# A change to a kernel

A Trainium2 kernel in Tile. Each change is traced through the code before it is run; then its result is given, and at the end why.

## The inputs

From the reference program:

~~~python
D_MODEL = 1024
BATCH = 1
SEQ = 512
DEPTH = 1
GRID_W = 64
CTX_LEN = 256
EPS = 1e-6
MLSTM_HEADS = 4
MLSTM_DH = 128
MLSTM_W = MLSTM_HEADS * MLSTM_DH
MLSTM_GATES = 2 * 2 * MLSTM_HEADS
MLSTM_CHUNK = 128
ATTN_Q_HEADS = 8
ATTN_KV_HEADS = 2
ATTN_GROUP = ATTN_Q_HEADS // ATTN_KV_HEADS
ATTN_DH = 64
ATTN_Q_W = ATTN_Q_HEADS * ATTN_DH
ATTN_KV_W = ATTN_KV_HEADS * ATTN_DH
WINDOW = 128
ATTN_BLOCK = 128
ROPE_BASE = 10000.0
ROPE_AXIS_FREQS = ATTN_DH // 4
N_BRANCH = 2
IN_SIZES = (MLSTM_W, MLSTM_W, MLSTM_W, MLSTM_W, MLSTM_GATES,
            ATTN_Q_W, ATTN_KV_W, ATTN_KV_W, N_BRANCH * D_MODEL)
D_IN = 4 * MLSTM_W + MLSTM_GATES + ATTN_Q_W + 2 * ATTN_KV_W + N_BRANCH * D_MODEL
PEER_HEADS = 8
PEER_N_KEYS = 128
PEER_N_EXPERTS = PEER_N_KEYS * PEER_N_KEYS
PEER_KEY_DIM = 256
PEER_HALF = PEER_KEY_DIM // 2
PEER_TOPK = 16
PEER_BLOCK = 128
kernel_name = 'hybrid_mlstm_swa_peer_dit_block'
_drawn_inputs = setup_inputs
def setup_inputs(seed: int = 0) -> dict:
    key = jax.random.key(seed)
    ks = jax.random.split(key, 24)
    f32 = jnp.float32
    def nrm(k, shape, s):
        return jax.random.normal(k, shape, f32) * s
    gate_base = jnp.tile(jnp.concatenate([jnp.zeros((MLSTM_HEADS,), f32),
                                          jnp.linspace(3.0, 6.0, MLSTM_HEADS, dtype=f32)]), 2)
    return {
        'x': nrm(ks[0], (BATCH, SEQ, D_MODEL), 1.0),
        'c': nrm(ks[1], (BATCH, D_MODEL), 1.0),
        'ctx': nrm(ks[2], (BATCH, CTX_LEN, D_MODEL), 1.0),
        'c_ctx': nrm(ks[3], (D_MODEL,), 1.0),
        'w_ada': nrm(ks[4], (DEPTH, D_MODEL, 6 * D_MODEL), D_MODEL ** -0.5),
        'b_ada': nrm(ks[5], (DEPTH, 6 * D_MODEL), 0.02),
        'norm_mix_g': 1.0 + nrm(ks[6], (DEPTH, D_MODEL), 0.02),
        'norm_ffn_g': 1.0 + nrm(ks[7], (DEPTH, D_MODEL), 0.02),
        'w_in': nrm(ks[8], (DEPTH, D_MODEL, D_IN), D_MODEL ** -0.5),
        'b_mgates': gate_base + nrm(ks[9], (DEPTH, MLSTM_GATES), 0.1),
        'mlstm_norm_g': 1.0 + nrm(ks[10], (DEPTH, MLSTM_W), 0.02),
        'attn_q_norm_g': 1.0 + nrm(ks[11], (DEPTH, ATTN_DH), 0.02),
        'attn_k_norm_g': 1.0 + nrm(ks[12], (DEPTH, ATTN_DH), 0.02),
        'attn_sink': nrm(ks[13], (DEPTH, ATTN_Q_HEADS), 0.5),
        'w_branch_m': nrm(ks[14], (DEPTH, MLSTM_W, D_MODEL), MLSTM_W ** -0.5),
        'w_branch_a': nrm(ks[15], (DEPTH, ATTN_Q_W, D_MODEL), ATTN_Q_W ** -0.5),
        'w_out': nrm(ks[16], (DEPTH, D_MODEL, D_MODEL), D_MODEL ** -0.5),
        'peer_w_query': nrm(ks[17], (DEPTH, D_MODEL, PEER_HEADS * PEER_KEY_DIM), D_MODEL ** -0.5),
        'peer_sub_keys': nrm(ks[18], (DEPTH, PEER_HEADS, 2, PEER_N_KEYS, PEER_HALF), PEER_HALF ** -0.5),
        'peer_u': nrm(ks[19], (DEPTH, PEER_N_EXPERTS, D_MODEL), D_MODEL ** -0.5),
        'peer_v': nrm(ks[20], (DEPTH, PEER_N_EXPERTS, D_MODEL), 0.5),
    }
def setup_inputs(seed=0):
    import zlib
    import numpy as np
    out = dict(_drawn_inputs(seed))
    spreads = {}
    factors = {'mlstm_norm_g': 11.234,
     'attn_q_norm_g': 8.0,
     'attn_k_norm_g': 8.0,
     'attn_sink': 8.0,
     'norm_ffn_g': 4.604}
    for name, (base, spread) in spreads.items():
        noise = np.random.default_rng([zlib.crc32(name.encode()), seed]).standard_normal(out[name].shape)
        drawn = base * np.exp(spread * noise) if base else spread * noise
        out[name] = __import__('jax').numpy.asarray(drawn.astype(out[name].dtype))
    for name, factor in factors.items():
        out[name] = (out[name] * factor).astype(out[name].dtype)
    return out
~~~

## The kernel

This version passes the check below. Parts that the changes do not touch are left out, as marked.

~~~python
import math
from contextlib import ExitStack
import numpy as np
import concourse.bass as bass
import concourse.tile as tile
from concourse import mybir
import concourse._compat as _compat
def _warn_once_fixed(msg, *args, **kwargs):
    kwargs.pop("level", None)
_compat.warn_once_per_call_stack = _warn_once_fixed
_compat.log.warn_once_per_call_stack = _warn_once_fixed
try:
# ... lines 13 to 16 left out
F32 = mybir.dt.float32
F32R = mybir.dt.float32r
F16 = mybir.dt.float16
I32 = mybir.dt.int32
U32 = mybir.dt.uint32
AF = mybir.ActivationFunctionType
ALU = mybir.AluOpType
AX = mybir.AxisListType
PSUM = bass.MemoryType.PSUM
T, TC, D = 512, 256, 1024
NB, NCB = 4, 2
EPS = 1e-6
NEG = -1e30
# ... lines 30 to 36 stand in the diff
    def dump(name, t):
        if dbg is not None and name in dbg:
            nc.sync.dma_start(dbg[name], t)
    def dump2(name, pr):
        if dbg is not None and name in dbg:
            for i in range(2):
                a = pr.t[i]
                nc.sync.dma_start(dbg[name][:, 4 * i:4 * i + 4], a if a.dtype == F32 else a.bitcast(F32))
    cst = ctx.enter_context(tc.tile_pool(name="cst", bufs=1))
    def load_const(name, shape):
        t = cst.tile(shape, F32, name="c_" + name)
        nc.sync.dma_start(t, A[name])
        return t
    def split(hi, lo, src):
        S.activation(hi, src, AF.Copy)
        V.tensor_tensor(out=lo, in0=src, in1=hi.bitcast(F32), op=ALU.subtract)
    gen = ctx.enter_context(tc.tile_pool(name="gen", bufs=GEN))
    wk = ctx.enter_context(tc.tile_pool(name="wk", bufs=2))
    wp = ctx.enter_context(tc.tile_pool(name="wp", bufs=3))
    dr = ctx.enter_context(tc.tile_pool(name="dr", bufs=1, space=bass.MemoryType.DRAM))
    ps1 = ctx.enter_context(tc.tile_pool(name="ps1", bufs=6, space=PSUM))
    ps2 = ctx.enter_context(tc.tile_pool(name="ps2", bufs=1, space=PSUM))
    def ga(shape, dt, name):
        return gen.tile(shape, dt, name=name, tag="A")
    def wb(shape, dt, name):
        return wk.tile(shape, dt, name=name, tag="B", bufs=WKB)
    def pst(shape, name="ps"):
        return ps1.tile(shape, F32, name=name, tag="ps")
    class Pair:
        def __init__(self, dt, n, name):
            self.t = [ga([128, 4, n], dt, name + str(i)) for i in range(2)]
        def __getitem__(self, i):
            k = i[1]
            return self.t[k // 4][(i[0], k % 4) + tuple(i[2:])]
    mod = cst.tile([128, 48], F32, name="mod")
    modc = cst.tile([128, 16], F32, name="modc")
    ident = load_const("ident", [128, 128])
    ones = cst.tile([128, 128], F32, name="ones")
# ... lines 75 to 81 stand in the diff
        S.activation(sig, silp[i], AF.Sigmoid)
        V.tensor_tensor(out=silp[i], in0=silp[i], in1=sig, op=ALU.mult)
    xT = Pair(F32, T, "xT")
    for i in range(2):
        nc.sync.dma_start(xT.t[i], A["xT"][:, 4 * i:4 * i + 4])
    xcT = ga([128, 8, TC], F32, "xcT")
    nc.sync.dma_start(xcT, A["ctxT"])
    b_ada = load_const("b_ada", [128, 48])
    g_mix = load_const("g_mix", [128, 8])
    g_ffn = load_const("g_ffn", [128, 8])
# ... lines 92 to 102 stand in the diff
        ada(j)
    V.tensor_tensor(out=mod[:, :16], in0=mod[:, :16], in1=b_ada[:, :16], op=ALU.add)
    V.tensor_tensor(out=modc, in0=modc, in1=b_ada[:, :16], op=ALU.add)
    def scale_gain(name, sc, g):
        a = cst.tile([128, 8], F32, name=name)
        V.scalar_tensor_tensor(out=a, in0=sc, scalar=1.0, in1=g, op0=ALU.add, op1=ALU.mult)
        return a
    a1 = scale_gain("a1", mod[:, 8:16], g_mix)
    ac1 = scale_gain("ac1", modc[:, 8:16], g_mix)
    def rms_rows(src, n):
        p = pst([128, n])
        for k in range(8):
            sq = wb([128, n], F32, "sq")
            G.tensor_tensor(out=sq, in0=src[:, k], in1=src[:, k], op=ALU.mult)
            PE.matmul(p, ones, sq, start=(k == 0), stop=(k == 7))
        r = wb([128, n], F32, "rr")
        S.activation(r, p, AF.Sqrt, bias=epsc, scale=1.0 / D)
        rr = wb([128, n], F32, "rr")
        V.reciprocal(out=rr, in_=r)
        return rr
    def modulate(src, r, a, sh, hi, lo, n, hook=None):
        for k in range(8):
            t = wb([128, n], F32, "t")
            V.tensor_tensor(out=t, in0=src[:, k], in1=r, op=ALU.mult)
            h = wb([128, n], F32, "hm")
            V.tensor_scalar(h, t, a[:, k:k + 1], sh[:, k:k + 1], op0=ALU.mult, op1=ALU.add)
            split(hi[:, k], lo[:, k], h)
# ... lines 130 to 134 left out
    hchi, hclo = ga([128, 8, TC], F32R, "hchi"), ga([128, 8, TC], F32R, "hclo")
# ... lines 136 to 139 left out
    def wtiles(src, col, n):
        for kt in range(4):
            raw = wp.tile([128, 2, n], F32, name="wraw", tag="wraw", bufs=WR)
            nc.sync.dma_start(raw, src[kt * 256:(kt + 1) * 256, col:col + n].rearrange("(a p) n -> p a n", p=128))
            whi = wp.tile([128, 2, n], F32R, name="whi", tag="whi", bufs=WH)
            wlo = wp.tile([128, 2, n], F32R, name="wlo", tag="wlo", bufs=WH)
            split(whi, wlo, raw)
            yield kt, whi, wlo
    def mm3(p, sh, sl, mh, ml, first, last):
        PE.matmul(p, sh, mh, start=first, stop=False)
        PE.matmul(p, sl, mh, start=False, stop=False)
        PE.matmul(p, sh, ml, start=False, stop=last)
# ... lines 152 to 154 left out
        for kt, whi, wlo in wtiles(A["w_in"], col, n):
# ... lines 156 to 170 left out
    _, px = project(cX, 272, [], range(6))
    gk = cst.tile([128, 6, 16], F32, name="gk")
    bg = load_const("b_mgates", [128, 16])
    akv = ga([128, 6, 256], F32, "akv")
    for b in range(6):
        S.activation(akv[:, b], px[b][:, :256], AF.Copy)
        V.tensor_tensor(out=gk[:, b], in0=px[b][:, 256:272], in1=bg, op=ALU.add)
    kT = ga([128, NH, T], F32, "kT")
    ktok = ga([128, NB, NH, DH], F32, "ktok")
    kvc_ = ga([128, 2056], F32, "kvc")
    kvc = kvc_[:, 0:1024].rearrange("p (b n) -> p b n", b=NCB)
    vL = ga([128, NB, NH, 129], F32, "vL")
    vC = kvc_[:, 1024:2056].rearrange("p (b h n) -> p b h n", b=NCB, h=NH)
    pf, pt = project(cK, 512, range(4), (4, 5))
    for h in range(4):
        S.activation(kT[:, h], pf[h], AF.Copy, scale=KSCALE)
    for b in (4, 5):
        V.tensor_scalar(kvc[:, b - 4], pt[b], KSCALE, None, op0=ALU.mult)
    _, pt = project(cV, 512, [], range(6))
    V.memset(vL[:, :, :, 128:129], 1.0)
    V.memset(vC[:, :, :, 128:129], 1.0)
    for b in range(6):
        dst = vL[:, b] if b < 4 else vC[:, b - 4]
        src = pt[b].rearrange("p (h d) -> p h d", h=4)
        if b % 2:
            V.tensor_copy(dst[:, :, 0:128], src)
        else:
            S.activation(dst[:, :, 0:128], src, AF.Copy)
    for b in range(4):
        p = pst([128, 4, 128])
        for h in range(4):
            PE.transpose(p[:, h], kT[:, h, b * 128:b * 128 + 128], ident)
        V.tensor_copy(ktok[:, b], p)
# ... lines 204 to 210 stand in the diff
    V.memset(zz, 0.0)
    gv = gk.rearrange("p b (d k h) -> p b d k h", d=2, k=2)
    sg = wk.tile([128, 6, 2, 4], F32, name="sg", bufs=1)
    sg2 = wk.tile([128, 6, 2, 4], F32, name="sg2", bufs=1)
    for d in range(2):
        S.activation(sg[:, :, d], gv[:, :, d, 1], AF.Abs)
        V.tensor_copy(zz[:, :, d, 0, d * 4:d * 4 + 4], gv[:, :, d, 0])
    S.activation(sg, sg, AF.Exp, scale=-1.0)
    S.activation(sg, sg, AF.Ln, bias=1.0)
    for d in range(2):
        V.tensor_scalar(sg2[:, :, d], gv[:, :, d, 1], 0.0, None, op0=ALU.min)
        V.tensor_tensor(out=zz[:, :, d, 1, d * 4:d * 4 + 4], in0=sg2[:, :, d], in1=sg[:, :, d], op=ALU.subtract)
    rowt = ga([8, 2, 768], F32, "rowt")
    rowt2 = ga([8, 2, 768], F32, "rowt2")
    for kind in range(2):
        r = rowt[:, kind]
        for c0, c1 in ((0, 4), (4, 6)):
            p = pst([8, (c1 - c0) * 128])
            for c in range(c0, c1):
                o = p[:, (c - c0) * 128:(c - c0 + 1) * 128]
                PE.matmul(o, zz[:, fwd_order[c], 0, kind], ident, start=True, stop=False)
                PE.matmul(o, zz[:, bwd_order[c], 1, kind], rev, start=False, stop=True)
# ... lines 233 to 235 left out
    zrow = cst.tile([8, 128], F32, name="zrow")
    V.memset(zrow, 0.0)
    for c in range(6):
        s = slice(c * 128, c * 128 + 128)
        V.tensor_tensor_scan(out=cb[:, s], data0=lf[:, s], data1=zrow, initial=0.0, op0=ALU.add, op1=ALU.add)
    RR = ga([128, 768], F32, "RR")
    V.memset(RR, 0.0)
    ee, nM, il, wl = (RR[32 * i:32 * i + 8] for i in range(4))
    er = li
    V.tensor_tensor(out=er, in0=li, in1=cb, op=ALU.subtract)
    V.tensor_copy(ee, er)
    ms = cst.tile([8, 8], F32, name="ms")
    V.memset(ms[:, 0:1], 0.0)
    for c in range(6):
        s = slice(c * 128, c * 128 + 128)
        last = slice(c * 128 + 127, c * 128 + 128)
        V.tensor_tensor_scan(out=Mx[:, s], data0=er[:, s], data1=er[:, s], initial=ms[:, c:c + 1],
                             op0=ALU.max, op1=ALU.max)
        V.tensor_tensor(out=ms[:, c + 1:c + 2], in0=Mx[:, last], in1=cb[:, last], op=ALU.add)
# ... lines 255 to 262 stand in the diff
        PE.matmul(p[:, c], RR[:, c * 128:c * 128 + 128], selT, start=True, stop=True)
    V.tensor_copy(cpos, p)
    dec = cst.tile([128, 6, 2, 4], F32, name="dec")
    p = pst([128, 6, 32])
    PE.matmul(p, lastp, cpos, start=True, stop=True)
    S.activation(dec, p.rearrange("p c (d q h) -> p c d q h", d=2, q=4)[:, :, :, 2], AF.Exp)
    ct = cst.tile([128, 6, 2, 4, 4], F32, name="ct")
    cposv = cpos.rearrange("p c (d q h) -> p c d q h", d=2, q=4)
    V.tensor_copy(ct[:, 4:6, 0], cposv[:, 0:2, 0])
    V.tensor_copy(ct[:, 0:4, 0], cposv[:, 2:6, 0])
    p = pst([128, 6, 16])
    PE.matmul(p, rev, cpos[:, :, 16:32], start=True, stop=True)
    pv = p.rearrange("p c (q h) -> p c q h", q=4)
    for c in range(6):
        V.tensor_copy(ct[:, bwd_order[c], 1], pv[:, c])
    wgt = cst.tile([128, 6, 2, 4], F32, name="wgt")
    inter = cst.tile([128, 4, 2, 4], F32, name="inter")
    enm = cst.tile([128, 4, 2, 4], F32, name="enm")
    S.activation(wgt, ct[:, :, :, 3], AF.Exp)
    S.activation(inter, ct[:, 0:4, :, 2], AF.Exp)
    for d in range(2):
        V.tensor_tensor(out=enm[:, :, d], in0=ct[:, 0:4, d, 0], in1=ct[:, 0:4, d, 1], op=ALU.add)
        V.tensor_tensor(out=enm[:, :, d], in0=enm[:, :, d], in1=gv[:, 0:4, d, 0], op=ALU.subtract)
# ... lines 286 to 296 stand in the diff
    for h in range(4):
        pS = pst([128, 4, 128])
        for c in range(4):
            s = slice(c * 128, c * 128 + 128)
            PE.matmul(pS[:, c], kT[:, h, s], qT[:, h, s], start=True, stop=True)
        for d in range(2):
            pD = pst([128, 4, 128])
            for c in range(4):
                PE.matmul(pD[:, c], ct[:, c, d, 1, h:h + 1].to_broadcast([128, 128]), ident, start=True, stop=True)
            dm = wb([128, 4, 128], F32, "dm")
            V.tensor_tensor(out=dm, in0=pD, in1=mmask[:, d:d + 1].to_broadcast([128, 4, 128]), op=ALU.add)
            for c in range(4):
                S.activation(dm[:, c], dm[:, c], AF.Exp, bias=ct[:, c, d, 0, h:h + 1])
            V.tensor_tensor(out=dm, in0=pS, in1=dm, op=ALU.mult)
            order = (fwd_order, bwd_order)[d]
            Cst = None
            for i, b in enumerate(order):
                vv = vL[:, b, h] if b < 4 else vC[:, b - 4, h]
                if b < 4:
                    pN = pst([128, 2, 256])
                    s = slice(b * 128, b * 128 + 128)
                    PE.matmul(pN[:, 0, 0:129], dm[:, b], vv, start=True, stop=True)
                    PE.matmul(pN[:, 1, 0:129], qT[:, h, s], Cst, start=True, stop=True)
                    S.activation(num[d][:, b, h], pN[:, 1, 0:129], AF.Copy, scale=inter[:, b, d, h:h + 1])
                    V.tensor_tensor(out=num[d][:, b, h], in0=pN[:, 0, 0:129], in1=num[d][:, b, h], op=ALU.add)
# ... lines 322 to 324 left out
                kw = wk.tile([128, 128], F32, name="kw", tag="kw", bufs=3)
                G.tensor_scalar(kw, kk, wgt[:, b, d, h:h + 1], None, op0=ALU.mult)
                pC = pst([128, 129])
                PE.matmul(pC, kw, vv, start=True, stop=True)
                Cn = wk.tile([128, 129], F32, name="Cst", tag="Cst", bufs=3)
# ... lines 330 to 339 left out
        V.tensor_tensor(out=den[:, d], in0=den[:, d], in1=enm[:, :, d], op=ALU.max)
    V.reciprocal(out=rden, in_=den)
# ... lines 342 to 346 left out
    V.tensor_tensor(out=hs, in0=hs, in1=num[1][:, :, :, 0:128], op=ALU.add)
    sqv = num[1][:, :, :, 0:128]
    G.tensor_tensor(out=sqv, in0=hs, in1=hs, op=ALU.mult)
    ssq = wk.tile([128, 4, 4], F32, name="ssq", bufs=1)
    V.tensor_reduce(out=ssq, in_=sqv, op=ALU.add, axis=AX.X)
    S.activation(ssq, ssq, AF.Sqrt, bias=epsc, scale=1.0 / DH)
    rs = wk.tile([128, 4, 4], F32, name="rs", bufs=1)
    V.reciprocal(out=rs, in_=ssq)
    V.tensor_tensor(out=hs, in0=hs, in1=rs[:, :, :, None].to_broadcast([128, 4, 4, 128]), op=ALU.mult)
    dump("hs", hs)
    pf, _ = project(cO, 512, range(4), [])
# ... lines 358 to 367 left out
        V.scalar_tensor_tensor(out=mt, in0=p, scalar=g_m[:, h:h + 1], in1=sigo[:, h], op0=ALU.mult, op1=ALU.mult)
# ... lines 369 to 381 left out
    _, pq = project(cAQ, 512, [], range(4))
    pk = ps2.tile([128, 768], F32, name="pS2")
# ... lines 384 to 394 left out
        V.tensor_reduce(out=rq[:, 0, h0:10], in_=sq[:, h0:10], op=ALU.add, axis=AX.X)
        S.activation(rq[:, 0, h0:10], rq[:, 0, h0:10], AF.Sqrt, bias=epsc, scale=1.0 / 64)
        V.reciprocal(out=rq[:, 1, h0:10], in_=rq[:, 0, h0:10])
        V.tensor_tensor(out=tt, in0=tt, in1=rq[:, 1, h0:10, None].to_broadcast([128, nh, 64]), op=ALU.mult)
        V.tensor_tensor(out=tt, in0=tt, in1=gain.rearrange("p (h d) -> p h d", h=10)[:, h0:10], op=ALU.mult)
# ... lines 400 to 419 left out
    for g in range(2):
# ... lines 421 to 423 left out
        for o in (a, z):
            V.tensor_tensor(out=kst[g][o, 1], in0=pk[a], in1=kst[g][a, 0].bitcast(F32), op=ALU.subtract)
    ahi, alo = ga([128, NB, 4, 128], F32R, "ahi"), ga([128, NB, 4, 128], F32R, "alo")
    for n in range(4):
        lat = [b for b in (n - 1, n, n + 1) if 0 <= b < 4]
        kb = [4, 5] + lat
        nk = len(kb)
        nl = len(lat) * 128
        po = pst([128, 4, 128])
        Pp = {}
        mx = wk.tile([128, 4, 8], F32, name="mx", tag="mx")
        for h in range(8):
            g, j = h // 4, h % 4
            ps = ps2.tile([128, 1024], F32, name="pS2")
            q = qst[g][:, n, j]
            for c in range(2):
                kk = kst[g][:, c]
                PE.matmul(ps[:, 256:512], q, kk[:, 512:768], start=(c == 0), stop=(c == 1))
                PE.matmul(ps[:, 512:512 + nl], q, kk[:, lat[0] * 128:lat[0] * 128 + nl], start=(c == 0), stop=(c == 1))
            sm = wb([128, 640], F32, "sm")
            so, si, mk = sm[:, 0:nk * 128], ps[:, 256:256 + nk * 128], amask[:, 0:nk * 128]
            if n == 0:
                so, si = (x.rearrange("p (a b) -> p a b", a=2) for x in (so, si))
                mk = amask[:, 0:640].rearrange("p (a b) -> p a b", b=128)
                mk = bass.AP(tensor=mk.tensor, offset=mk.offset, ap=[list(mk.ap[0]), [384, 2], [1, 256]])
            V.tensor_tensor_reduce(out=so, in0=si, in1=mk, scale=1.0, scalar=sink[:, h:h + 1],
                                   op0=ALU.add, op1=ALU.max, accum_out=mx[:, 0, h:h + 1])
            V.tensor_scalar(mx[:, 1, h:h + 1], mx[:, 0, h:h + 1], -1.0, None, op0=ALU.mult)
            S.activation(sm[:, 0:nk * 128], sm[:, 0:nk * 128], AF.Exp, bias=mx[:, 1, h:h + 1],
                         accum_out=mx[:, 2, h:h + 1])
            Pp[h] = sm
        V.tensor_tensor(out=mx[:, 3], in0=sink, in1=mx[:, 0], op=ALU.subtract)
        S.activation(mx[:, 3], mx[:, 3], AF.Exp)
# ... lines 457 to 463 stand in the diff
                pp = pst([128, 4, 128])
                for j in range(4):
                    PE.transpose(pp[:, j], Pp[4 * g + j][:, i * 128:i * 128 + 128], ident)
                pt_ = wb([128, 4, 128], F32, "pTs")
                if (i + g) % 2:
                    V.tensor_copy(pt_, pp)
                else:
                    S.activation(pt_, pp, AF.Copy)
                pts.append(pt_)
            for g in range(2):
                PE.matmul(po[64 * g:64 * g + 64], akv[:, blk, 128 + 64 * g:192 + 64 * g], pts[g],
# ... lines 475 to 483 stand in the diff
        sgs = []
        for br in range(2):
            gm = wp.tile([128, 8, 128], F32, name="wraw", tag="wraw", bufs=WR)
            col = cG + br * 1024 + n * 128
            nc.sync.dma_start(gm, A["w_in"][:, col:col + 128].rearrange("(a p) n -> p a n", p=128))
            whi = wp.tile([128, 8, 128], F32R, name="whi", tag="whi", bufs=WH)
            wlo = wp.tile([128, 8, 128], F32R, name="wlo", tag="wlo", bufs=WH)
            split(whi, wlo, gm)
            p = pst([128, T])
            for k in range(8):
                mm3(p, whi[:, k], wlo[:, k], hhi[:, k], hlo[:, k], k == 0, k == 7)
            s_ = wb([128, T], F32, "sgm")
            S.activation(s_, p, AF.Sigmoid)
            sgs.append(s_)
        wbr = wp.tile([128, 2, 4, 128], F32, name="wraw", tag="wraw", bufs=WR)
        for br, nm in ((0, "w_bm"), (1, "w_ba")):
            nc.sync.dma_start(wbr[:, br], A[nm][:, n * 128:n * 128 + 128].rearrange("(a p) n -> p a n", p=128))
        whi = wp.tile([128, 2, 4, 128], F32R, name="whi", tag="whi", bufs=WH)
        wlo = wp.tile([128, 2, 4, 128], F32R, name="wlo", tag="wlo", bufs=WH)
        split(whi, wlo, wbr)
        pz = []
        for br, (ah, al) in enumerate(((mhi, mlo), (ahi, alo))):
            p = pst([128, T])
            for k in range(4):
# ... lines 508 to 511 left out
                mm3(p, whi[:, br, k], wlo[:, br, k], mh, ml, k == 0, k == 3)
            pz.append(p)
        z0 = wb([128, T], F32, "sgm")
        V.tensor_tensor(out=sgs[0], in0=pz[0], in1=sgs[0], op=ALU.mult)
        V.tensor_tensor(out=sgs[1], in0=pz[1], in1=sgs[1], op=ALU.mult)
        G.tensor_tensor(out=z0, in0=sgs[0], in1=sgs[1], op=ALU.add)
        split(zh[n // 4][:, n % 4], zl[n // 4][:, n % 4], z0)
    g1 = mod[:, 16:24]
    x1T = Pair(F32, T, "x1T")
    for n in range(8):
        wo = wp.tile([128, 8, 128], F32, name="wraw", tag="wraw", bufs=WR)
        nc.sync.dma_start(wo, A["w_out"][:, n * 128:n * 128 + 128].rearrange("(a p) n -> p a n", p=128))
        whi = wp.tile([128, 8, 128], F32R, name="whi", tag="whi", bufs=WH)
        wlo = wp.tile([128, 8, 128], F32R, name="wlo", tag="wlo", bufs=WH)
        split(whi, wlo, wo)
        p = pst([128, T])
        for k in range(8):
            mm3(p, whi[:, k], wlo[:, k], zh[k // 4][:, k % 4], zl[k // 4][:, k % 4], k == 0, k == 7)
        xr = wb([128, T], F32, "xr")
        nc.sync.dma_start(xr, A["xT"][:, n])
        V.scalar_tensor_tensor(out=x1T[:, n], in0=p, scalar=g1[:, n:n + 1], in1=xr, op0=ALU.mult, op1=ALU.add)
    dump2("x1T", x1T)
    a2 = scale_gain("a2", mod[:, 32:40], g_ffn)
    rl = rms_rows(x1T, T)
    h2hi, h2lo = Pair(F32R, T, "h2hi"), Pair(F32R, T, "h2lo")
    TS = SB * 128
    TD = T - TS
    if SB:
        tokh = ga([128, 2, D], F32, "tokh")
    def to_tok(k, h):
        if SB:
            p = pst([128, 128])
            PE.transpose(p, h[:, 0:128], ident)
            V.tensor_copy(tokh[:, 0, k * 128:k * 128 + 128], p)
# ... lines 546 to 552 stand in the diff
            p = pst([128, 4, 128])
            for k in range(4):
# ... lines 555 to 567 stand in the diff
        sk = wk.tile([128, 128], F32, name="sk", tag="sk")
        nc.sync.dma_start(sk, A["subkT"][hp])
        whi = wp.tile([128, 8, 128], F32R, name="whi", tag="whi", bufs=WH)
        wlo = wp.tile([128, 8, 128], F32R, name="wlo", tag="wlo", bufs=WH)
        split(whi, wlo, wq)
        p = pst([128, T])
        for k in range(8):
            mm3(p, whi[:, k], wlo[:, k], h2hi[:, k], h2lo[:, k], k == 0, k == 7)
        qs = wb([128, T], F32, "qs")
        S.activation(qs, p, AF.Copy)
        p = pst([128, 4, 128])
        for b in range(4):
# ... lines 580 to 640 stand in the diff
            if b == 0:
                dump("pick", pk_)
        return
    gtiles = {}
    def gather(src, idx, s):
        if s % 2 == 0:
            gtiles[0] = ga([128, 2, D], F32, "gath")
        t = gtiles[0][:, s % 2]
        G.indirect_dma_start(out=t, out_offset=None, in_=src,
                             in_offset=bass.IndirectOffsetOnAxis(ap=idx[:, s:s + 1], axis=0))
        return t
    if SB:
        pick = choose(0)
        fi = wb([128, 2, 128], F32, "fi")
        idx = wk.tile([128, 2, 128], I32, name="idx", bufs=1)
        V.scalar_tensor_tensor(out=fi[:, 0], in0=pick[:, 0], scalar=128.0, in1=pick[:, 1], op0=ALU.mult, op1=ALU.add)
        V.scalar_tensor_tensor(out=fi[:, 1], in0=pick[:, 1], scalar=128.0, in1=pick[:, 0], op0=ALU.mult, op1=ALU.add)
        V.tensor_copy(idx, fi)
        gw = wk.tile([128, 2, 128], F32, name="gw", bufs=1)
        V.tensor_copy(gw[:, 1], pick[:, 2])
        urows = A["u"]
        vrows = A["v"].rearrange("a b d -> (a b) d")
        for s in range(128):
            t = gather(urows, idx[:, 0], s)
            V.tensor_tensor_reduce(out=t, in0=t, in1=tokh[:, 0], scale=1.0, scalar=0.0,
                                   op0=ALU.mult, op1=ALU.add, accum_out=gw[:, 0, s:s + 1])
        S.activation(gw[:, 0], gw[:, 0], AF.Gelu_apprx_tanh)
        V.tensor_tensor(out=gw[:, 0], in0=gw[:, 0], in1=gw[:, 1], op=ALU.mult)
        for s in range(128):
            t = gather(vrows, idx[:, 1], s)
            if s == 0:
                V.tensor_scalar(tokh[:, 1], t, gw[:, 0, 0:1], None, op0=ALU.mult)
            else:
# ... lines 674 to 710 stand in the diff
                                 AF.Copy, scale=1.0 / 16384.0)
# ... lines 712 to 749 stand in the diff
        for b in range(4 - SB):
# ... lines 751 to 757 stand in the diff
            src = tokh[:, 1, d_] if b < SB else accs[b - SB][c]
            y = wb([128, 512], F32, "y")
            V.tensor_tensor(out=y, in0=src, in1=g2r[:, d_], op=ALU.mult)
            xr = wb([128, 512], F32, "xr")
            nc.sync.dma_start(xr, x1d[:, b, d_])
            V.tensor_tensor(out=y, in0=y, in1=xr, op=ALU.add)
            nc.sync.dma_start(out[b * 128:b * 128 + 128, d_], y)
def rope_tables():
    rows = T // 64
    row = np.repeat(np.arange(rows), 64).astype(np.float32)
    col = np.tile(np.arange(64), rows).astype(np.float32)
    inv = (np.float32(10000.0) ** (-np.arange(16, dtype=np.float32) / np.float32(16))).astype(np.float32)
    ang = np.concatenate([row[:, None] * inv, col[:, None] * inv], axis=-1).astype(np.float32)
    t = np.stack([np.cos(ang), np.sin(ang)], 1).astype(np.float32)
    return np.ascontiguousarray(t.reshape(4, 128, 2, 32).transpose(1, 0, 2, 3))
# ... lines 773 to 800 stand in the diff
    ct = np.ascontiguousarray
    f = {}
    f["xT"] = ct(a["x"][0].T.reshape(8, 128, T).transpose(1, 0, 2))
    f["ctxT"] = ct(a["ctx"][0].T.reshape(8, 128, TC).transpose(1, 0, 2))
    f["c"] = a["c"].reshape(1, D)
    f["c_ctx"] = a["c_ctx"].reshape(1, D)
    f["w_adaT"] = ct(a["w_ada"][0].T.reshape(48, 128, D))
    col = lambda v, n: ct(v.reshape(n, 128).T)
    f["b_ada"] = col(a["b_ada"][0], 48)
    f["g_mix"] = col(a["norm_mix_g"][0], 8)
    f["g_ffn"] = col(a["norm_ffn_g"][0], 8)
    f["g_mlstm"] = col(a["mlstm_norm_g"][0], 4)
    w = a["w_in"][0]
    hp = np.arange(512).reshape(2, 4, 64).transpose(1, 0, 2).reshape(-1)
    f["w_in"] = np.concatenate([w[:, 0:2048], w[:, 2064:2576][:, hp], w[:, 2576:2832], w[:, 2048:2064], w[:, 2832:]], axis=1)
    f["b_mgates"] = np.tile(a["b_mgates"][0], (128, 1))
    f["qkgain"] = np.tile(np.concatenate([np.tile(a["attn_q_norm_g"][0], 8), np.tile(a["attn_k_norm_g"][0], 2)]), (128, 1))
    f["sink"] = np.tile(a["attn_sink"][0], (128, 1))
    f["w_bm"] = a["w_branch_m"][0]
    f["w_ba"] = ct(a["w_branch_a"][0][hp])
    f["w_out"] = a["w_out"][0]
    f["w_q"] = a["peer_w_query"][0]
    f["subkT"] = ct(a["peer_sub_keys"][0].reshape(16, 128, 128).transpose(0, 2, 1))
    f["uT"] = ct(a["peer_u"][0].reshape(128, 128, 8, 128).transpose(1, 3, 2, 0))
    f["u"] = a["peer_u"][0]
    f["v"] = ct(a["peer_v"][0].reshape(128, 128, D).transpose(1, 0, 2))
    f.update(constants())
    return f
def kernel(**inputs):
# ... lines 830 to 833 left out
    A = {}
    for k, v in arrays.items():
        A[k[3:]] = nc.dram_tensor(k, v.shape, mybir.dt.from_np(v.dtype), kind="ExternalInput").ap()
# ... lines 837 to 842 left out
~~~

## The check

Each version is built for the chip and then run in the instruction-level simulator with its race detector on. The run must end, and the outputs must be finite and agree with the reference within bounds. A version can fail by a data race, a semaphore race, a deadlock, NaN or inf, wrong values, a read of memory that it has not written, or a refusal by the build. The simulator fills memory that was never written with NaN and refuses most reads of bytes that still belong to an earlier tile. Tile gives a tile its slot at its first write; tiles of one tag take their slots in the order in which the code first writes them, while other ready work may be reordered; a deadlock over slots is found when the kernel is built.

## Change 1, to the kernel above

~~~diff
--- before.py
+++ after.py
@@ -30,7 +30,8 @@
 KSCALE = 128.0 ** -0.5
 NH, DH = 4, 128
 SB = 1
-GEN, WKB, WR, WH = 14, 12, 4, 3
+N1 = 48
+GEN, WKB, WR, WH = 15, 12, 4, 3
 def body(ctx, tc, A, out, dbg=None, peer=True):
     nc = tc.nc
     V, S, G, PE = nc.vector, nc.scalar, nc.gpsimd, nc.tensor
@@ -75,7 +76,7 @@
     V.memset(ones, 1.0)
     epsc = cst.tile([128, 1], F32, name="epsc")
     V.memset(epsc, EPS)
-    silp = [wk.tile([128, D], F32, name="sil", bufs=1), ga([128, D], F32, "silc")]
+    silp = [ga([128, D], F32, "sil"), ga([128, D], F32, "silc")]
     for i, nm in enumerate(("c", "c_ctx")):
         nc.sync.dma_start(silp[i], A[nm].to_broadcast([128, D]))
         sig = ga([128, D], F32, "sig")
@@ -92,11 +93,11 @@
     def ada(j):
         w = wp.tile([128, D], F32, name="wraw", tag="wraw", bufs=WR)
         nc.sync.dma_start(w, A["w_adaT"][j])
-        junk = wk.tile([128, D], mybir.dt.bfloat16, name="junk", bufs=1)
+        junk = wb([128, D], mybir.dt.bfloat16, "junk")
         V.tensor_tensor_reduce(out=junk, in0=w, in1=silp[0], scale=1.0, scalar=0.0,
                                op0=ALU.mult, op1=ALU.add, accum_out=mod[:, j:j + 1])
         if j < 16:
-            junk2 = wk.tile([128, D], mybir.dt.bfloat16, name="junk", bufs=1)
+            junk2 = wb([128, D], mybir.dt.bfloat16, "junk")
             V.tensor_tensor_reduce(out=junk2, in0=w, in1=silp[1], scale=1.0, scalar=0.0,
                                    op0=ALU.mult, op1=ALU.add, accum_out=modc[:, j:j + 1])
     for j in range(16):
@@ -204,7 +205,9 @@
     dump("gk", gk)
     dump("vL", vL)
     dump("ktok", ktok)
-    rev = load_const("rev", [128, 128])
+    pc = ga([128, 128 + 128 + 256 + 32], F32, "pc")
+    nc.sync.dma_start(pc, A["pc"])
+    rev, lastp, mmask, selT = pc[:, 0:128], pc[:, 128:256], pc[:, 256:512].rearrange("p (d t) -> p d t", d=2), pc[:, 512:544]
     fwd_order = [4, 5, 0, 1, 2, 3]
     bwd_order = [5, 4, 3, 2, 1, 0]
     zz = wk.tile([128, 6, 2, 2, 8], F32, name="zz", bufs=1)
@@ -255,8 +258,6 @@
         V.tensor_scalar(il[:, s], Mx[:, s], -1.0, ms[:, c:c + 1], op0=ALU.mult, op1=ALU.add)
         V.tensor_scalar(wl[:, s], er[:, s], Mx[:, last], None, op0=ALU.subtract)
     V.tensor_scalar(nM, Mx, -1.0, None, op0=ALU.mult)
-    selT = load_const("sel", [128, 32])
-    lastp = load_const("lastp", [128, 128])
     cpos = wk.tile([128, 6, 32], F32, name="cpos", bufs=1)
     p = pst([128, 6, 32])
     for c in range(6):
@@ -286,11 +287,13 @@
     S.activation(enm, enm, AF.Exp)
     dump("enm", enm)
     dump("ct", ct)
+    for j in range(16, 48):
+        ada(j)
+    V.tensor_tensor(out=mod[:, 16:48], in0=mod[:, 16:48], in1=b_ada[:, 16:48], op=ALU.add)
     qT = ga([128, NH, T], F32, "qT")
     pf, _ = project(cQ, 512, range(4), [])
     for h in range(4):
         S.activation(qT[:, h], pf[h], AF.Copy)
-    mmask = load_const("mmask", [128, 2, 128])
     num = {}
     for d in range(2):
         num[d] = ga([128, NB, NH, 129], F32, "num%d" % d)
@@ -457,7 +460,7 @@
         V.tensor_tensor(out=mx[:, 2], in0=mx[:, 2], in1=mx[:, 3], op=ALU.add)
         V.reciprocal(out=mx[:, 0], in_=mx[:, 2])
         for h in range(8):
-            G.tensor_scalar(Pp[h][:, 0:nk * 128], Pp[h][:, 0:nk * 128], mx[:, 0, h:h + 1], None, op0=ALU.mult)
+            V.tensor_scalar(Pp[h][:, 0:nk * 128], Pp[h][:, 0:nk * 128], mx[:, 0, h:h + 1], None, op0=ALU.mult)
         for i, blk in enumerate(kb):
             pts = []
             for g in range(2):
@@ -475,9 +478,6 @@
                           start=(i == 0), stop=(i == nk - 1))
         split(ahi[:, n], alo[:, n], po)
     dump("ahi", ahi.bitcast(F32))
-    for j in range(16, 48):
-        ada(j)
-    V.tensor_tensor(out=mod[:, 16:48], in0=mod[:, 16:48], in1=b_ada[:, 16:48], op=ALU.add)
     zh = [ga([128, 4, T], F32R, "zhi%d" % i) for i in range(2)]
     zl = [ga([128, 4, T], F32R, "zlo%d" % i) for i in range(2)]
     for n in range(8):
@@ -546,7 +546,6 @@
     modulate(x1T, rl, a2, mod[:, 24:32], h2hi, h2lo, T, hook=to_tok)
     dump2("h2hi", h2hi)
     x1d = dr.tile([128, 4, D], F32, name="x1d")
-    g2r = ga([128, D], F32, "g2r")
     for b in range(4):
         xt = wp.tile([128, D], F32, name="wraw", tag="wraw", bufs=WR)
         for c in range(2):
@@ -555,13 +554,56 @@
                 PE.transpose(p[:, k], x1T[:, 4 * c + k, b * 128:b * 128 + 128], ident)
             V.tensor_copy(xt[:, c * 512:c * 512 + 512], p)
         nc.sync.dma_start(x1d[:, b], xt)
-    for c in range(2):
-        p = pst([128, 4, 128])
-        for k in range(4):
-            PE.matmul(p[:, k], mod[:, 40 + 4 * c + k:41 + 4 * c + k].to_broadcast([128, 128]), ident,
-                      start=True, stop=True)
-        V.tensor_copy(g2r[:, c * 512:c * 512 + 512], p)
+    iota16 = cst.tile([128, 16, 16], F16, name="iota16")
+    nc.sync.dma_start(iota16, A["iota16"])
+    iota = cst.tile([128, 128, 4], F16, name="iota")
+    nc.sync.dma_start(iota, A["iota"])
+    def top16(src, val, ids):
+        V.max(out=val[:, 0:8], in_=src)
+        V.max_index(ids[:, 0:8], val[:, 0:8], src)
+        V.match_replace(out=src, in_to_replace=val[:, 0:8], in_values=src, imm_value=-3e38)
+        V.max(out=val[:, 8:16], in_=src)
+        V.max_index(ids[:, 8:16], val[:, 8:16], src)
+    def choose(b):
+        vals, ids = cands[b]
+        idf = wb([128, 16, 16], F16, "idf")
+        V.tensor_copy(idf, ids)
+        cand = sc[b].rearrange("p (h c) n -> p h (c n)", h=8)
+        vv = vals.rearrange("p (h c) k -> p h c k", c=2)
+        G.tensor_tensor(out=cand.rearrange("p h (a b) -> p h a b", a=16),
+                        in0=vv[:, :, 0, :, None].to_broadcast([128, 8, 16, 16]),
+                        in1=vv[:, :, 1, None, :].to_broadcast([128, 8, 16, 16]), op=ALU.add)
+        top = wb([128, 8, 16], F32, "top")
+        pos = wb([128, 8, 16], U32, "pos")
+        for h in range(8):
+            top16(cand[:, h], top[:, h], pos[:, h])
+        ab = wb([128, 2, 128], U32, "ab")
+        pf_ = pos.rearrange("p h k -> p (h k)")
+        V.tensor_scalar(ab[:, 0], pf_, 4, None, op0=ALU.logical_shift_right)
+        V.tensor_scalar(ab[:, 1], pf_, 15, None, op0=ALU.bitwise_and)
+        abf = wb([128, 2, 8, 16], F16, "abf")
+        V.tensor_copy(abf.rearrange("p c h k -> p c (h k)"), ab)
+        pick = wb([128, 3, 128], F32, "pick")
+        idv = idf.rearrange("p (h c) k -> p h c k", c=2)
+        ohs = sc[b].rearrange("p h n -> p (h n)").bitcast(F16).rearrange("p (c h a k) -> p c h a k", c=2, h=8, a=16)
+        for c in range(2):
+            oh = ohs[:, c]
+            V.tensor_tensor(out=oh, in0=iota16[:, None].to_broadcast([128, 8, 16, 16]),
+                            in1=abf[:, c, :, None, :].to_broadcast([128, 8, 16, 16]), op=ALU.is_equal)
+            G.tensor_tensor(out=oh, in0=oh, in1=idv[:, :, c, :, None].to_broadcast([128, 8, 16, 16]), op=ALU.mult)
+            V.tensor_reduce(out=pick[:, c].rearrange("p (h k) -> p h k", h=8), in_=oh.rearrange("p h a k -> p h k a"),
+                            op=ALU.add, axis=AX.X)
+        sm = wk.tile([128, 2, 8], F32, name="psm", tag="psm", bufs=1)
+        ex = wb([128, 8, 16], F32, "ex")
+        V.tensor_tensor(out=ex, in0=top, in1=top[:, :, 0:1].to_broadcast([128, 8, 16]), op=ALU.subtract)
+        S.activation(ex, ex, AF.Exp)
+        V.tensor_reduce(out=sm[:, 0], in_=ex, op=ALU.add, axis=AX.X)
+        V.reciprocal(out=sm[:, 1], in_=sm[:, 0])
+        V.tensor_tensor(out=pick[:, 2].rearrange("p (h k) -> p h k", h=8), in0=ex,
+                        in1=sm[:, 1, :, None].to_broadcast([128, 8, 16]), op=ALU.mult)
+        return pick
     sc = [ga([128, 16, 128], F32, "sc%d" % b) for b in range(4)]
+    cands = [(wb([128, 16, 16], F32, "vals"), wb([128, 16, 16], U32, "ids")) for b in range(4)]
     for hp in range(16):
         wq = wp.tile([128, 8, 128], F32, name="wraw", tag="wraw", bufs=WR)
         nc.sync.dma_start(wq, A["w_q"][:, hp * 128:hp * 128 + 128].rearrange("(a p) n -> p a n", p=128))
@@ -580,61 +622,8 @@
             PE.matmul(p[:, b], qs[:, b * 128:b * 128 + 128], sk, start=True, stop=True)
         for b in range(4):
             S.activation(sc[b][:, hp], p[:, b], AF.Copy)
+            top16(sc[b][:, hp], cands[b][0][:, hp], cands[b][1][:, hp])
     dump("sc0", sc[0])
-    iota16 = load_const("iota16", [128, 16])
-    iota = cst.tile([128, 128], F16, name="iota")
-    iof = load_const("iota128", [128, 128])
-    V.tensor_copy(iota, iof)
-    def choose(b):
-        vals = wb([128, 16, 16], F32, "vals")
-        ids = wb([128, 16, 16], U32, "ids")
-        for hp in range(16):
-            s_ = sc[b][:, hp]
-            V.max(out=vals[:, hp, 0:8], in_=s_)
-            V.max_index(ids[:, hp, 0:8], vals[:, hp, 0:8], s_)
-            V.match_replace(out=s_, in_to_replace=vals[:, hp, 0:8], in_values=s_, imm_value=-3e38)
-            V.max(out=vals[:, hp, 8:16], in_=s_)
-            V.max_index(ids[:, hp, 8:16], vals[:, hp, 8:16], s_)
-        idf = wb([128, 16, 16], F32, "idf")
-        V.tensor_copy(idf, ids)
-        cand = sc[b].rearrange("p (h c) n -> p h (c n)", h=8)
-        vv = vals.rearrange("p (h c) k -> p h c k", c=2)
-        G.tensor_tensor(out=cand.rearrange("p h (a b) -> p h a b", a=16),
-                        in0=vv[:, :, 0, :, None].to_broadcast([128, 8, 16, 16]),
-                        in1=vv[:, :, 1, None, :].to_broadcast([128, 8, 16, 16]), op=ALU.add)
-        top = wb([128, 8, 16], F32, "top")
-        pos = wb([128, 8, 16], U32, "pos")
-        for h in range(8):
-            s_ = cand[:, h]
-            V.max(out=top[:, h, 0:8], in_=s_)
-            V.max_index(pos[:, h, 0:8], top[:, h, 0:8], s_)
-            V.match_replace(out=s_, in_to_replace=top[:, h, 0:8], in_values=s_, imm_value=-3e38)
-            V.max(out=top[:, h, 8:16], in_=s_)
-            V.max_index(pos[:, h, 8:16], top[:, h, 8:16], s_)
-        ab = wb([128, 2, 128], U32, "ab")
-        pf_ = pos.rearrange("p h k -> p (h k)")
-        V.tensor_scalar(ab[:, 0], pf_, 4, None, op0=ALU.logical_shift_right)
-        V.tensor_scalar(ab[:, 1], pf_, 15, None, op0=ALU.bitwise_and)
-        abf = wb([128, 2, 128], F32, "abf")
-        V.tensor_copy(abf, ab)
-        pick = wb([128, 3, 128], F32, "pick")
-        idv = idf.rearrange("p (h c) k -> p h c k", c=2)
-        for c in range(2):
-            oh = sc[b].rearrange("p h n -> p (h n)").rearrange("p (q a) -> p q a", a=16)
-            V.tensor_tensor(out=oh, in0=iota16[:, None, :].to_broadcast([128, 128, 16]),
-                            in1=abf[:, c, :, None].to_broadcast([128, 128, 16]), op=ALU.is_equal)
-            oh4 = oh.rearrange("p (h k) a -> p h k a", h=8)
-            G.tensor_tensor(out=oh4, in0=oh4, in1=idv[:, :, c, None, :].to_broadcast([128, 8, 16, 16]), op=ALU.mult)
-            V.tensor_reduce(out=pick[:, c], in_=oh, op=ALU.add, axis=AX.X)
-        sm = wk.tile([128, 2, 8], F32, name="psm", tag="psm", bufs=1)
-        ex = wb([128, 8, 16], F32, "ex")
-        V.tensor_tensor(out=ex, in0=top, in1=top[:, :, 0:1].to_broadcast([128, 8, 16]), op=ALU.subtract)
-        S.activation(ex, ex, AF.Exp)
-        V.tensor_reduce(out=sm[:, 0], in_=ex, op=ALU.add, axis=AX.X)
-        V.reciprocal(out=sm[:, 1], in_=sm[:, 0])
-        V.tensor_tensor(out=pick[:, 2].rearrange("p (h k) -> p h k", h=8), in0=ex,
-                        in1=sm[:, 1, :, None].to_broadcast([128, 8, 16]), op=ALU.mult)
-        return pick
     if not peer:
         for b in range(4):
             pk_ = choose(b)
@@ -674,37 +663,37 @@
                 V.scalar_tensor_tensor(out=tokh[:, 1], in0=t, scalar=gw[:, 0, s:s + 1], in1=tokh[:, 1],
                                        op0=ALU.mult, op1=ALU.add)
     NGR, GS = 32, 4
-    ohp = ctx.enter_context(tc.tile_pool(name="ohp", bufs=3))
     Gd = dr.tile([NGR, 128, TD, GS], F32, name="Gd")
-    pT = ga([128, 4, 128 * (4 - SB)], F32, "pT")
+    pT16 = ga([128, 4, 128 * (4 - SB)], F16, "pT16")
     for b in range(SB, 4):
         pick = choose(b)
         p = pst([128, 3, 128])
         for c in range(3):
             PE.transpose(p[:, c], pick[:, c], ident)
         s_ = slice((b - SB) * 128, (b - SB) * 128 + 128)
-        V.tensor_copy(pT[:, 0:2, s_], p[:, 0:2])
+        S.activation(pT16[:, 0:2, s_], p[:, 0:2], AF.Copy)
         gs = wk.tile([128, 128], F32, name="gs", tag="gs", bufs=1)
         S.activation(gs, p[:, 2], AF.Copy, scale=16384.0)
-        g16 = wk.tile([128, 128], F16, name="g16", tag="g16", bufs=1)
-        V.tensor_copy(g16, gs)
-        V.tensor_copy(pT[:, 2, s_], g16)
-        V.tensor_tensor(out=pT[:, 3, s_], in0=gs, in1=pT[:, 2, s_], op=ALU.subtract)
+        V.tensor_copy(pT16[:, 2, s_], gs)
+        V.tensor_tensor(out=pT16[:, 3, s_], in0=gs, in1=pT16[:, 2, s_], op=ALU.subtract)
         for tg in range(4):
             stg = [ga([128, 16, 32, GS], F32, "stg%d" % i) for i in range(2)]
             t0 = (b - SB) * 128 + tg * 32
             for tp in range(4):
                 p = ps2.tile([128, 8, 128], F32, name="pS2")
+                ts_ = t0 + tp * 8
+                bc = lambda c: pT16[:, c, ts_:ts_ + 8].rearrange("p (u t) -> p u t", u=2)[:, :, None, :].to_broadcast([128, 2, 128, 4])
+                io = iota[:, None].to_broadcast([128, 2, 128, 4])
+                oa = wb([128, 2, 128, 4], F16, "oa")
+                ob = [wb([128, 2, 128, 4], F16, "ob%d" % i) for i in range(3)]
+                V.tensor_tensor(out=oa, in0=io, in1=bc(0), op=ALU.is_equal)
+                V.tensor_tensor(out=ob[0], in0=io, in1=bc(1), op=ALU.is_equal)
+                for c in range(2):
+                    V.tensor_tensor(out=ob[1 + c], in0=ob[0], in1=bc(2 + c), op=ALU.mult)
                 for ti in range(8):
-                    t = t0 + tp * 8 + ti
-                    oa = ohp.tile([128, 128], F16, name="oa")
-                    ob = ohp.tile([128, 2, 128], F16, name="ob")
-                    V.tensor_scalar(oa, iota, pT[:, 0, t:t + 1], None, op0=ALU.is_equal)
                     for c in range(2):
-                        V.tensor_scalar(ob[:, c], iota, pT[:, 1, t:t + 1], pT[:, 2 + c, t:t + 1],
-                                        op0=ALU.is_equal, op1=ALU.mult)
-                    PE.matmul(p[:, ti], oa, ob[:, 0], start=True, stop=False)
-                    PE.matmul(p[:, ti], oa, ob[:, 1], start=False, stop=True)
+                        PE.matmul(p[:, ti], oa[:, ti // 4, :, ti % 4], ob[1 + c][:, ti // 4, :, ti % 4],
+                                  start=(c == 0), stop=(c == 1))
                 for i in range(2):
                     S.activation(stg[i][:, :, tp * 8:tp * 8 + 8],
                                  p[:, :, i * 64:i * 64 + 64].rearrange("p t (g i) -> p g t i", g=16),
@@ -712,38 +701,30 @@
             for i in range(2):
                 nc.sync.dma_start(Gd[i * 16:i * 16 + 16, :, t0:t0 + 32].rearrange("g p t i -> p g (t i)"),
                                   stg[i].rearrange("p g t i -> p g (t i)"))
-    Sd = dr.tile([NGR, 128, GS, TD], F32, name="Sd")
-    for i2 in range(128):
-        if i2 % GS == 0:
-            St = ga([128, GS, TD], F32, "St")
-        ur = wp.tile([128, 8, 128], F32, name="wraw", tag="wraw", bufs=WR)
-        nc.sync.dma_start(ur, A["uT"][i2])
-        uh = wp.tile([128, 8, 128], F32R, name="whi", tag="whi", bufs=WH)
-        ul = wp.tile([128, 8, 128], F32R, name="wlo", tag="wlo", bufs=WH)
-        S.activation(uh, ur, AF.Copy)
-        (V if i2 % 3 == 0 else G).tensor_tensor(out=ul, in0=ur, in1=uh.bitcast(F32), op=ALU.subtract)
-        p = pst([128, TD])
+    Sd = dr.tile([N1 // GS, 128, GS, TD], F32, name="Sd")
+    state = {}
+    def halves(src, i2):
+        raw = wp.tile([128, 1024], F32, name="wraw", tag="wraw", bufs=WR)
+        nc.sync.dma_start(raw, src)
+        hi = wp.tile([128, 1024], F32R, name="whi", tag="whi", bufs=WH)
+        lo = wp.tile([128, 1024], F32R, name="wlo", tag="wlo", bufs=WH)
+        S.activation(hi, raw, AF.Copy)
+        (V if i2 % 3 == 0 else G).tensor_tensor(out=lo, in0=raw, in1=hi.bitcast(F32), op=ALU.subtract)
+        return hi, lo
+    def u_part(i2, p, dst):
+        uh, ul = halves(A["uT"][i2].rearrange("p k n -> p (k n)"), i2)
         for k in range(8):
-            mm3(p, uh[:, k], ul[:, k], h2hi[:, k, TS:], h2lo[:, k, TS:], k == 0, k == 7)
-        S.activation(St[:, i2 % GS], p, AF.Gelu_apprx_tanh)
-        if i2 % GS == GS - 1:
-            nc.scalar.dma_start(Sd[i2 // GS], St)
-    accs = [[pst([128, 512], "acc") for _ in range(2)] for _ in range(4 - SB)]
-    for i2 in range(128):
+            s_ = slice(k * 128, k * 128 + 128)
+            mm3(p, uh[:, s_], ul[:, s_], h2hi[:, k, TS:], h2lo[:, k, TS:], k == 0, k == 7)
+        S.activation(dst, p, AF.Gelu_apprx_tanh)
+    def v_part(i2, act):
         gi = i2 % GS
         if gi == 0:
-            Gt = ga([128, TD, GS], F32, "Gt")
-            nc.sync.dma_start(Gt, Gd[i2 // GS])
-            St = ga([128, GS, TD], F32, "St")
-            nc.sync.dma_start(St, Sd[i2 // GS])
-        vr = wp.tile([128, 1024], F32, name="wraw", tag="wraw", bufs=WR)
-        nc.sync.dma_start(vr, A["v"][i2])
-        vh = wp.tile([128, 1024], F32R, name="whi", tag="whi", bufs=WH)
-        vl = wp.tile([128, 1024], F32R, name="wlo", tag="wlo", bufs=WH)
-        S.activation(vh, vr, AF.Copy)
-        (V if i2 % 3 == 0 else G).tensor_tensor(out=vl, in0=vr, in1=vh.bitcast(F32), op=ALU.subtract)
+            state["G"] = ga([128, TD, GS], F32, "Gt")
+            nc.sync.dma_start(state["G"], Gd[i2 // GS])
+        vh, vl = halves(A["v"][i2], i2 + 1)
         w = wb([128, TD], F32, "w")
-        V.tensor_tensor(out=w, in0=St[:, gi], in1=Gt[:, :, gi], op=ALU.mult)
+        V.tensor_tensor(out=w, in0=act, in1=state["G"][:, :, gi], op=ALU.mult)
         wh = wb([128, TD], F32R, "wh")
         wl_ = wb([128, TD], F32R, "wl")
         split(wh, wl_, w)
@@ -751,7 +732,32 @@
             s_ = slice(b * 128, b * 128 + 128)
             for c in range(2):
                 d_ = slice(c * 512, c * 512 + 512)
-                mm3(accs[b][c], wh[:, s_], wl_[:, s_], vh[:, d_], vl[:, d_], i2 == 0, i2 == 127)
+                mm3(accs[b][c], wh[:, s_], wl_[:, s_], vh[:, d_], vl[:, d_], i2 == N1 % 128, i2 == (N1 - 1) % 128)
+    for i2 in range(N1):
+        if i2 % GS == 0:
+            St = ga([128, GS, TD], F32, "St")
+        u_part(i2, pst([128, TD]), St[:, i2 % GS])
+        if i2 % GS == GS - 1:
+            nc.scalar.dma_start(Sd[i2 // GS], St)
+    accs = [[pst([128, 512], "acc") for _ in range(2)] for _ in range(4 - SB)]
+    for i2 in range(N1, 128):
+        if i2 % 2 == 0:
+            p2 = ps2.tile([128, 2, 512], F32, name="pS2")
+        a_ = wb([128, TD], F32, "act")
+        u_part(i2, p2[:, i2 % 2, :TD], a_)
+        v_part(i2, a_)
+    for i2 in range(N1):
+        if i2 % GS == 0:
+            St = ga([128, GS, TD], F32, "St")
+            nc.sync.dma_start(St, Sd[i2 // GS])
+        v_part(i2, St[:, i2 % GS])
+    g2r = ga([128, D], F32, "g2r")
+    for c in range(2):
+        p = pst([128, 4, 128])
+        for k in range(4):
+            PE.matmul(p[:, k], mod[:, 40 + 4 * c + k:41 + 4 * c + k].to_broadcast([128, 128]), ident,
+                      start=True, stop=True)
+        V.tensor_copy(g2r[:, c * 512:c * 512 + 512], p)
     for b in range(4):
         for c in range(2):
             d_ = slice(c * 512, c * 512 + 512)
@@ -773,28 +779,25 @@
 def constants():
     c = {}
     c["ident"] = np.eye(128, dtype=np.float32)
-    c["rev"] = np.ascontiguousarray(np.eye(128, dtype=np.float32)[::-1])
     sel = np.zeros((128, 32), np.float32)
     for d in range(2):
         for q in range(4):
             for h in range(4):
                 sel[q * 32 + d * 4 + h, d * 16 + q * 4 + h] = 1
-    c["sel"] = sel
     lastp = np.zeros((128, 128), np.float32)
     lastp[127] = 1
-    c["lastp"] = lastp
     i = np.arange(128)
     mm = np.zeros((128, 2, 128), np.float32)
     mm[:, 0][i[:, None] > i[None, :]] = NEG
     mm[:, 1][i[:, None] < i[None, :]] = NEG
-    c["mmask"] = mm
+    c["pc"] = np.concatenate([np.eye(128, dtype=np.float32)[::-1], lastp, mm.reshape(128, 256), sel], axis=1)
     am = np.zeros((128, 640), np.float32)
     am[:, 256:384][i[None, :] < i[:, None]] = NEG
     am[:, 512:640][i[None, :] > i[:, None]] = NEG
     c["amask"] = am
     c["rope"] = rope_tables()
-    c["iota16"] = np.tile(np.arange(16, dtype=np.float32), (128, 1))
-    c["iota128"] = np.tile(np.arange(128, dtype=np.float32), (128, 1))
+    c["iota16"] = np.tile(np.repeat(np.arange(16, dtype=np.float16), 16).reshape(16, 16), (128, 1, 1))
+    c["iota"] = np.tile(np.repeat(np.arange(128, dtype=np.float16), 4).reshape(128, 4), (128, 1, 1))
     return c
 def layout(inputs):
     a = {k: np.asarray(v) for k, v in inputs.items()}
~~~

### Trace

1. Hunks in order.
 - `GEN` 14 to 15 (tag "A"); `N1 = 48` added.
 - `sil` moves from a `wk` slot to tag "A".
 - `junk` moves to tag "B" (12 slots).
 - `rev`, `lastp`, `mmask`, `selT` become slices of one tag "A" tile `pc`; three constant loads are removed.
 - `ada(16..47)` and the `b_ada` add for `mod[:, 16:48]` move ahead of `qT`.
 - The `Pp` scaling goes from `G` to `V`.
 - The early `g2r` block is removed.
 - `choose` uses F16 one-hots and reads `cands`, eight tag "B" tiles filled in the `hp` loop by `top16`.
 - `pT` becomes the F16 `pT16`; one-hots are built eight tokens at a time in tag "B"; pool `ohp` goes.
 - `Sd` shrinks to 12 groups; the u and v passes are fused for `i2` 48..127; `accs` (six `pst` tiles), `p2` in `ps2`.
 - `g2r` is built after the expert loops with two `pst` tiles.
 - Constants are repacked: `pc`, `iota16`, `iota`.

2. SBUF space. The largest tag "A" tile is `[128, NB, NH, 129]` F32, 8256 bytes, so one more slot adds 8256. Freed: `sil` 4096, `junk` 2048, `ohp` 3 x (256 + 512) = 2304, `g16` 256, and old constants 512 + 128 + 512 + 1024 + 64 + 256 + 512 = 3008. Added constants: 512 + 1024 = 1536. Net: 8256 + 1536 - 11712 = -1920 bytes. The largest tag "B" tile remains `sm` at 2560, above the new 2048-byte ones. The footprint shrinks.

3. `pc` layout. Columns are 128 + 128 + 256 + 32 = 544. The host concatenates rev, lastp, mm reshaped to 256, and sel, in that order. The slices 0:128, 128:256, 256:512, 512:544 match, and the load precedes the first reader, the matmul with `rev`.

4. Tag "A" around the gates. Does holding `sil`, `silc` and `pc` longer exhaust 15 slots? At `RR`: four for `hhi`/`hlo` (taking these as two pairs; their allocation is left out), akv, kT, ktok, kvc, vL (5), pc, sil, silc, rowt, rowt2, RR. That is 4 + 5 + 6 = 15. `hchi`/`hclo` had their last use in the `cV` projection, as `cQ` takes no context blocks. `qT` follows `ada`, after which `sil` and `silc` release; `rowt` and `RR` release by `cpos`. The printed lines fit exactly.

5. Gate values. `mod[:, 16:48]` is written by `ada` and biased before `g1`, `a2`, `mod[:, 24:32]` and `g2r` read it. `b_ada` is loaded early in `cst`. Earlier readers touch only `mod[:, :16]`.

6. `cands` in tag "B". Eight slots are held, with `qs` rotating in the other four. `choose(0)` takes idf (9), then `vals` and `ids` of block 0 release after `cand` and `idf`, leaving 6 + idf; top, pos, ab, abf and pick bring 12, and `pos` also releases after `ab`. `ex` follows release of idf, ab and abf. No cycle. Later blocks hold fewer.

7. One-hot in `choose`. `sc[b]` is 2048 F32, or 4096 F16 = 2 x 8 x 16 x 16, so the view is exact, and the candidate scores in it are dead after `pos`. `oh` is ordered (h, a, k): `iota16[a, k]` = a, `abf` varies over h and k, and `idv[:, :, c, :, None]` varies over h and a. The reduction over a after `p h k a` yields the key id, at most 127, exact in F16.

8. Expert one-hots. `iota` is `[128, 128, 4]` with value equal to the middle index; `bc(c)` takes 8 tokens as 2 x 4, broadcast to `[128, 2, 128, 4]`. Token `ti` reads `[:, ti // 4, :, ti % 4]`, the matching token. `pT16` rows 2 and 3 are the high and low weight halves. The product `ob[0] * bc(2 + c)` equals the former is_equal-then-multiply. Both matmul operands are F16 in SBUF. In `p [128, 8, 128]` each token opens and closes its group before the next, so a cleared bit in a shared bank harms no open sum.

9. Fused loop, PSUM flags. `p2` is `[128, 2, 512]`, one bank per half; each `u_part` group stays in its own bank. The first accumulation trip is `i2 = 48`, where `i2 == N1 % 128` gives start; a middle trip, 100, sets neither flag; after 127 come 0..47, and `i2 == 47` gives stop. Each acc owns a bank, so `start` clears only its own. `Gt` reloads at 48, 52, ..., 124, 0, ..., 44, aligned with `gi == 0`. `Sd` has 48 // 4 = 12 groups, indices 0..11 written before they are read back.

10. PSUM slots. `ps1` has `bufs=6`, and `pst` gives every tile `tag="ps"` whatever its name. `accs` is 2 x (4 - 1) = 6 tiles, first written at `i2 = 48` and accumulated through 47. They take all six slots; the fused loop's scores use `ps2`, and the third loop allocates nothing in `ps1`.

11. Then `g2r`: `p = pst([128, 4, 128])`, written by `PE.matmul(p[:, k], ...)`. Which slot can it take? By the tag's order of first writes, `p` follows the six `accs`, so an `acc` must release. An `acc` is last read by `src = tokh[:, 1, d_] if b < SB else accs[b - SB][c]` in `V.tensor_tensor(out=y, in0=src, in1=g2r[:, d_], ...)`. No earlier line copies an `acc` out.

12. That read needs `g2r[:, d_]`, which is written only by `V.tensor_copy(g2r[:, c * 512:c * 512 + 512], p)`. For c = 0: `p` waits for an `acc` to release; the `acc` waits for its multiply; the multiply waits for `g2r[:, 0:512]`; that waits for `p`. For d_ = 512:1024 the same holds with the second `p`. The tile with b = 0 reads `tokh` and frees no PSUM slot. Could reordering put `p` earlier? The matmul reads only `mod` and `ident`, ready long before, but a tag's tiles take slots in code order, so it stays behind the accs. In the earlier version the `g2r` block stood before the accs, where slots rotated freely.

13. Forecast. The SBUF, indexing and flag checks close. The slot cycle in steps 11 and 12 holds for every schedule and is met when the kernel is built, before any value is computed. A deadlock over tag "ps" is expected.

Verdict before the run: it deadlocks (chance of passing: 4 in 100).

### Result

The version deadlocked.

~~~text
DeadlockException: Deadlock detected!
Tile ps_16161 (needed by I-16162, InstMatmult from kernel.py::758) is waiting for a slot of tag 'ps' (without tag= or offset=, a tile's tag is its name) of pool 'ps1' (bufs=6); all of that tag's slots are held by acc_9626, acc_9627, acc_9628, acc_9629, acc_9630, acc_9631.
If the tiles on a line above must be live at the same time, raise bufs= for their tag or give some of them another tag.
  line 841, in kernel: with tile.TileContext(nc) as tc:
~~~

## Trying a fix

Steps 11 and 12 found this fault: ps_16161 is the first `p` of the moved `g2r` block, and acc_9626 to acc_9631 hold all six slots of 'ps'. The repair must give `p` PSUM outside that tag; `pS2`, idle after the fused loop, keeps the late block.

~~~diff
--- before.py
+++ after.py
@@ -754,5 +754,5 @@
     g2r = ga([128, D], F32, "g2r")
     for c in range(2):
-        p = pst([128, 4, 128])
+        p = ps2.tile([128, 4, 128], F32, name="pS2")
         for k in range(4):
             PE.matmul(p[:, k], mod[:, 40 + 4 * c + k:41 + 4 * c + k].to_broadcast([128, 128]), ident,
~~~

The last `p2` releases after the activation of trip 127, so the first new `pS2` tile needs no `acc` released. The second waits only for the first copy into `g2r`. Each tile is 2048 bytes per partition, within the existing 4096-byte slot, so PSUM stays at 6 + 2 banks, and SBUF is unchanged. The remaining risk is a fault in the fused loop or the F16 one-hots that the build failure kept from running; the trace's arithmetic there looks sound. Chance of passing: 88 in 100.

The patched version passed the check.

The run confirms that `p` outside tag `ps` lets the build finish, and that the fused loop, the F16 one-hots and the flags pass together; no run tested them alone, and the patched version was not run on a chip. The patch cures the fault for the check. Little is given up: both `g2r` tiles share one slot, so the second waits for the first copy. That the repair must give `p` PSUM outside tag `ps` is too strict: the block put back ahead of `accs`, where it stood before the change, would not stand behind them either, though no run tried that.

## Why change 1 failed

The rule that decides is Tile's slot rule, printed under The check: tiles of one tag are first written in code order, so a later tile cannot overtake the accumulators that hold the slots. `pst` puts every tile under one tag whatever its name.

Before the change, the `g2r` block stood ahead of `accs`, where `ps` slots still rotated, so its copies were done before the accumulators took them.

On a chip. The build stops while the instructions are being ordered, so no program exists and nothing reaches a chip.

The trace in hindsight. Steps 10 to 12 decided it. Step 4 is false in one point: `silc` is `silp[1]`, which `ada` reads only under `if j < 16:`, so it releases after the early `ada(15)` and is not held to `RR`. By the step's own list the count there is 14 of 15 slots, not an exact fit; the verdict does not rest on it. Step 4 took `hhi`/`hlo` as four tag "A" slots from left-out lines, and its release of the gate rows also leans on left-out lines. Since the patched version differs from the failing one only in the PSUM tile of the `g2r` block and passed, the tag "A" fit, the tag "B" rotation of step 6, the one-hots and the start/stop flags hold in the simulator.

To carry over. When a block that needs a tile, in PSUM or SBUF, is moved behind long-lived tiles of the same tag, count the slots of that tag, and if those tiles hold all of them, check whether the release of every one waits for that block's result.
